# A change to a kernel

A Trainium2 kernel in raw Bass. Each change is traced through the code before it is run; then its result is given, and at the end why.

## The inputs

From the reference program:

~~~python
D_MODEL = 1024
BATCH = 1
SEQ = 1024
DEPTH = 1
DEC_BATCH = 1
DEC_SEQ = 64
PAST_LEN = 512
CHUNK = 64
D_CONV = 1024
CONV_W = 3
N_HEADS = 16
N_KV_HEADS = 4
HEAD_DIM = 64
GQA_GROUP = N_HEADS // N_KV_HEADS
WINDOW = 128
WINDOW_CHUNKS = WINDOW // CHUNK
ROPE_THETA = 10000.0
ATTN_SCALE = HEAD_DIM ** -0.5
N_EXPERTS = 64
TOP_K = 8
N_EXPERT_GROUPS = 8
TOPK_GROUPS = 4
D_EXPERT = 256
D_SHARED = 256
ROUTED_SCALE = 2.5
DISPATCH_BLOCK = 128
EPS = 1e-6
Q_DIM = N_HEADS * HEAD_DIM
KV_DIM = N_KV_HEADS * HEAD_DIM
SPLITS = (D_CONV, D_CONV, D_CONV, Q_DIM, KV_DIM, KV_DIM, D_MODEL, D_MODEL)
D_IN = sum(SPLITS)
kernel_name = 'hybrid_stream_conv_swa_moe_step'
_drawn_inputs = setup_inputs
def setup_inputs(seed: int = 0) -> dict:
    key = jax.random.key(seed)
    ks = jax.random.split(key, 24)
    def nrm(k, shape, s):
        return jax.random.normal(k, shape, jnp.float32) * s
    L = DEPTH
    return {
        'x_prompt': nrm(ks[0], (BATCH, SEQ, D_MODEL), 1.0),
        'x_sample': nrm(ks[1], (DEC_BATCH, DEC_SEQ, D_MODEL), 1.0),
        'cache_k': nrm(ks[2], (L, DEC_BATCH, WINDOW, N_KV_HEADS, HEAD_DIM), 1.0),
        'cache_v': nrm(ks[3], (L, DEC_BATCH, WINDOW, N_KV_HEADS, HEAD_DIM), 1.0),
        'state_conv': nrm(ks[4], (L, DEC_BATCH, CONV_W - 1, D_CONV), 1.0),
        'c_prompt': nrm(ks[5], (BATCH, D_MODEL), 1.0),
        'c_sample': nrm(ks[6], (DEC_BATCH, D_MODEL), 1.0),
        'w_ada': nrm(ks[7], (L, D_MODEL, 6 * D_MODEL), 0.5 * D_MODEL ** -0.5),
        'b_ada': nrm(ks[8], (L, 6 * D_MODEL), 0.02),
        'w_in': nrm(ks[9], (L, D_MODEL, D_IN), D_MODEL ** -0.5),
        'w_conv': nrm(ks[10], (L, CONV_W, D_CONV), CONV_W ** -0.5),
        'w_conv_out': nrm(ks[11], (L, D_CONV, D_MODEL), D_CONV ** -0.5),
        'w_attn_o': nrm(ks[12], (L, Q_DIM, D_MODEL), Q_DIM ** -0.5),
        'attn_sinks': nrm(ks[13], (L, N_HEADS), 0.5),
        'w_mix_out': nrm(ks[14], (L, D_MODEL, D_MODEL), D_MODEL ** -0.5),
        'w_router': nrm(ks[15], (L, D_MODEL, N_EXPERTS), D_MODEL ** -0.5),
        'router_bias': nrm(ks[16], (L, N_EXPERTS), 0.01),
        'w_exp_gate': nrm(ks[17], (L, N_EXPERTS, D_MODEL, D_EXPERT), D_MODEL ** -0.5),
        'w_exp_up': nrm(ks[18], (L, N_EXPERTS, D_MODEL, D_EXPERT), D_MODEL ** -0.5),
        'w_exp_down': nrm(ks[19], (L, N_EXPERTS, D_EXPERT, D_MODEL), D_EXPERT ** -0.5),
        'w_sh_gate': nrm(ks[20], (L, D_MODEL, D_SHARED), D_MODEL ** -0.5),
        'w_sh_up': nrm(ks[21], (L, D_MODEL, D_SHARED), D_MODEL ** -0.5),
        'w_sh_down': nrm(ks[22], (L, D_SHARED, D_MODEL), D_SHARED ** -0.5),
        'final_gain': 1.0 + nrm(ks[23], (D_MODEL,), 0.02),
    }
def setup_inputs(seed=0):
    import zlib
    import numpy as np
    out = dict(_drawn_inputs(seed))
    spreads = {}
    factors = {'attn_sinks': 8.0, 'final_gain': 2.904}
    for name, (base, spread) in spreads.items():
        noise = np.random.default_rng([zlib.crc32(name.encode()), seed]).standard_normal(out[name].shape)
        drawn = base * np.exp(spread * noise) if base else spread * noise
        out[name] = __import__('jax').numpy.asarray(drawn.astype(out[name].dtype))
    for name, factor in factors.items():
        out[name] = (out[name] * factor).astype(out[name].dtype)
    return out
~~~

## The kernel

This version passes the check below. Parts that the changes do not touch are left out, as marked.

~~~python
import numpy as np
import concourse.bass as bass
from concourse import mybir
from contextlib import ExitStack
F32 = mybir.dt.float32
F32R = mybir.dt.float32r
BF16 = mybir.dt.bfloat16
I32 = mybir.dt.int32
ALU = mybir.AluOpType
ACT = mybir.ActivationFunctionType
AX = mybir.AxisListType
P = 128
D = 1024
KT = D // P
# ... lines 15 to 17 left out
NT = -(-TOK // P)
PAST = 512
CHUNK = 64
WINDOW = 128
NQ, NKV, HD = 16, 4, 64
HALF = HD // 2
SCALE = HD ** -0.5
NE, TOPK, NG, GS, TOPG = 64, 8, 8, 8, 4
# ... lines 26 to 44 left out
C_ID = 0
# ... lines 46 to 86 left out
def rows_of(t):
    return P if t < NT - 1 else TOK - (NT - 1) * P
ROUNDS = [(k, 0, x) for k in range(KT) for x in range(2)] + [(k, 1, 0) for k in range(KT)]
class Program:
    def __init__(self, nc, I, O):
        self.nc, self.I, self.O = nc, I, O
# ... lines 93 to 104 left out
    def kept_sem(self, name):
        return self.top.enter_context(self.nc.semaphore(name))
# ... lines 107 to 135 left out
            self.con = self.sb("con", [P, C_END])
# ... lines 137 to 207 left out
    def front(self):
        nc, I = self.nc, self.I
        S = self.sem
# ... lines 211 to 226 left out
        with ExitStack() as st:
            sb = lambda n, s, d=F32: st.enter_context(nc.sbuf_tensor(n, s, d))
            ps = lambda n, s, d=F32: st.enter_context(nc.psum_tensor(n, s, d))
# ... lines 230 to 246 left out
            x, xn, junk = work[:, 0:3, :], work[:, 3:5, :], self.n1_junk
            ss, m, r, ri = (sb(f"n1_{n}", [P, NT]) for n in ("ss", "m", "r", "ri"))
# ... lines 249 to 257 left out
            pt = [ps(f"qk_pt{i}", [P, 4, P]) for i in range(2)]
# ... lines 259 to 262 left out
            with nc.Block() as block:
                @block.sync
                def _(sp):
                    self.clear_old(sp)
                    def step(s):
# ... lines 268 to 273 left out
                        for half in range(2):
                            at = rnd * 2048 + half * 1024
                            sp.dma_start(ring_half(s, half), w_ada[k][:, at:at + 1024]).then_inc(sem, 16)
# ... lines 277 to 417 left out
                def _(dve):
                    link = self.link_of(dve, "dve")
                    def norm(t):
                        R = rows_of(t)
                        dve.wait_ge(sq, t + 1)
                        dve.tensor_scalar(m[:R, t:t + 1], ss[:R, t:t + 1], 1.0 / D, EPS, ALU.mult, ALU.add).then_inc(ms, 1)
# ... lines 424 to 438 left out
                    def row(rnd):
                        dve.wait_ge(ada_step, (rnd + 1) * KT)
                        dve.scalar_tensor_tensor(mrow[:, rnd, :], pm[:, :], one[:, rnd:rnd + 1], mrow[:, rnd, :],
                                                 ALU.add, ALU.add).then_inc(row_done, 1)
                    def rope(u):
# ... lines 444 to 449 left out
                        halves = lambda v: v[:R, 0:nh * HD].rearrange("p (h s d) -> p h s d", s=2, d=HALF)
# ... lines 451 to 517 left out
                    for h in range(2):
                        half = slice(h * CHUNK, (h + 1) * CHUNK)
# ... lines 520 to 524 left out
                def _(act):
# ... lines 526 to 529 left out
                    act.dma_start(self.con[:, :], I["con"]).then_inc(self.loaded_con, 16)
# ... lines 531 to 549 left out
                    def values(u):
# ... lines 551 to 554 left out
                        if t >= NT - 2:
                            act.copy(vkeep[:R, t - NT + 2, :], v).then_inc(vst, 1)
# ... lines 557 to 575 left out
                    def split_w(cb):
                        act.wait_ge(w_loaded, 16 * (cb + 1))
                        for k in range(KT):
# ... lines 579 to 582 left out
                            act.copy(w[0][:, k, :], raw[:, k, :]).then_inc(w_hi, 1)
# ... lines 584 to 604 left out
                    act.copy(kT[:, :, SEQ:SEQ + WINDOW], pt[NU % 2][:, :, :]).then_inc(q_ev, 1)
    def attention(self):
        nc, I = self.nc, self.I
        S = self.sem
# ... lines 609 to 627 left out
        with ExitStack() as st:
            sb = lambda n, s, d=F32: st.enter_context(nc.sbuf_tensor(n, s, d))
            ps = lambda n, s, d=F32: st.enter_context(nc.psum_tensor(n, s, d))
# ... lines 631 to 640 left out
            pt = sb("at_pt", [P, 2, 2, 384])
# ... lines 642 to 644 left out
            with nc.Block() as block:
# ... lines 646 to 660 left out
                def _(pe):
                    def scores(u):
# ... lines 663 to 666 left out
                        for i in (0, 2, 1, 3):
                            half, g = slice(i // 2 * HD, i // 2 * HD + HD), hf * 2 + i % 2
# ... lines 669 to 672 left out
                    def transposes(u):
# ... lines 674 to 678 left out
                        for h in range(2):
                            if w == 3 * CHUNK:
                                pair = pr[:, u % 2, 2 * h:2 * h + 2, :].rearrange("p a k -> p (a k)")
# ... lines 682 to 710 left out
                def _(dve):
                    link = self.link_of(dve, "dve")
                    def head(u):
# ... lines 714 to 720 left out
                        dve.tensor_tensor(ds_[:, b2, :], sink[:, hf * 4:hf * 4 + 4], nm[:, b2, :], ALU.add).then_inc(mx, 1)
# ... lines 722 to 737 left out
                def _(act):
# ... lines 739 to 751 left out
                    def evac(u):
# ... lines 753 to 758 left out
                        act.copy(pt[rows, u % 2, :, cols], pT[rows, :, cols]).then_inc(ev, 1)
# ... lines 760 to 773 left out
    def conv_branch(self):
        nc, I, O = self.nc, self.I, self.O
        S = self.sem
# ... lines 777 to 786 left out
        with ExitStack() as st:
            sb = lambda n, s, d=F32: st.enter_context(nc.sbuf_tensor(n, s, d))
            ps = lambda n, s, d=F32: st.enter_context(nc.psum_tensor(n, s, d))
# ... lines 790 to 807 left out
            with nc.Block() as block:
# ... lines 809 to 854 left out
                def _(act):
                    def split(i, jj):
                        act.wait_ge(w_loaded[jj % 3], i * 32 + (jj // 3 * 16 + 16))
                        act.copy(wp[jj % 3][0][:, :, :], w[jj % 3][:, :, :]).then_inc(w_hi, 1)
                    def step(i, last):
                        for jj in range(6):
                            s = jj // 3
                            act.wait_ge(job, i * 6 + (jj + 1))
                            if jj % 3 == 0:
                                act.wait_ge(x_read, i * 2 + (s + 1))
                                act.copy(cb[s][:, 0:2 * WIDE].rearrange("p (c n) -> p c n", n=WIDE), ph[(3 * s) % 2][:, 0:2, 0:WIDE])
                                act.copy(cb[s][:, 2 * WIDE:TOK], ph[(3 * s) % 2][:, 2, 0:TOK - 2 * WIDE]).then_inc(c_read, 1)
# ... lines 867 to 875 left out
                    act.copy(trow[:, :], ph[0][0:32, 0, 0:P]).then_inc(tail_ev, 1)
# ... lines 877 to 897 left out
                        def link(ins):
                            count[0] += 1
                            ins.then_inc(own, 1)
                            dve.wait_ge(own, i * PER + count[0])
# ... lines 902 to 937 left out
    def branch(self, name, gate_at, out_name, x32, x_hi, x_lo):
        nc, I = self.nc, self.I
        S = self.sem
# ... lines 941 to 955 left out
        with ExitStack() as st:
            sb = lambda n, s, d=F32: st.enter_context(nc.sbuf_tensor(n, s, d))
            ps = lambda n, s, d=F32: st.enter_context(nc.psum_tensor(n, s, d))
# ... lines 959 to 965 left out
            with nc.Block() as block:
# ... lines 967 to 1003 left out
                def _(pe):
                    with pe.Fori(0, KT) as i:
                        for o, (v, read) in enumerate(((h, sig), (x, y))):
                            pe.wait_ge(read, i + 1)
                            pe.wait_ge(w_hi, i * 2 + (o + 1))
                            for k, pw, px in ROUNDS:
                                if (k, pw) == (0, 1):
                                    pe.wait_ge(w_lo, i * 2 + (o + 1))
                                if o and (pw, px) == (0, 0):
                                    pe.wait_ge(x_lo_done, k + 1)
                                for c, (a, b) in enumerate(THIRDS):
                                    last = pe.matmul(ph[o][:, c, 0:b - a], wp[o][pw][:, k, :], v[px][:, k, a:b],
                                                     start=(k, pw, px) == ROUNDS[0], stop=(k, pw, px) == ROUNDS[-1])
                            last.then_inc(job, 1)
                @block.scalar
                def _(act):
                    def split(o, i):
                        act.wait_ge(loaded, i * 80 + (o * 64 + 16) if first else i * 32 + (o * 16 + 16))
                        act.copy(wp[o][0][:, :, :], w[:, :, :]).then_inc(w_hi, 1)
# ... lines 1023 to 1034 left out
                    for k in range(KT):
                        act.copy(x[0][:, k, :], x32[:, k, :]).then_inc(x_hi_done, 1)
# ... lines 1037 to 1041 left out
                def _(dve):
# ... lines 1043 to 1046 left out
                    def step(i, last):
# ... lines 1048 to 1057 left out
                        else:
                            last_part.then_inc(summed, 1)
                            dve.wait_ge(summed, i + 1)
                            dve.tensor_tensor(dst, dst, t[:, :], ALU.add).then_inc(y, 1)
# ... lines 1062 to 1072 left out
    def mix_and_route(self):
        nc, I = self.nc, self.I
        S = self.sem
        w_loaded, bc_loaded, x_loaded = self.mix_w_loaded, self.mix_bc_loaded, self.mix_x_loaded
        wr_loaded, mixed, x2_done, sq, ms, rt, h2_ready, t_done, t_ev, lg, sig = map(
# ... lines 1078 to 1080 left out
        bias_l, chosen, mask_ready, ranked, counted, size_ready, size_rows, order_ready, order_rows, nblk_ready, less_ready, start_done, \
            cmp_ready, eb_done, hot, hot_used = map(
                S, ("rt_bias", "rt_chosen", "rt_mask", "rt_ranked", "rt_counted", "rt_size_ready", "rt_size_rows", "rt_order_ready",
                    "rt_order_rows", "rt_nblk", "rt_less", "rt_start", "rt_cmp", "rt_eb", "rt_hot", "rt_hot_used"))
        order_known = S("rt_order_known")
        self.first_w = [self.kept_sem(f"ex_w{i}") for i in range(3)]
        self.rows_gathered = [self.kept_sem(f"ex_rows_gathered{i}") for i in range(2)]
        sx_hi, sx_lo, sw_hi, sw_lo, places, cleared, equal = map(
            S, ("sh_x_hi", "sh_x_lo", "sh_w_hi", "sh_w_lo", "rt_places", "rt_cleared", "rt_equal"))
        sh_down_loaded = S("sh_w_down")
        sh_loaded, sh_prod, sh_sig, sh_gated, sh_done = map(S, ("sh_w", "sh_prod", "sh_sig", "sh_gated", "sh_done"))
        con, mT = self.con, self.mT
        h2T = mT
        place_x = self.place_x
        RING = 16
# ... lines 1096 to 1100 left out
        m_hi, m_lo, w_hi, w_lo = map(S, ("mx_m_hi", "mx_m_lo", "mx_w_hi", "mx_w_lo"))
# ... lines 1102 to 1106 left out
        with ExitStack() as st:
            sb = lambda n, s, d=F32: st.enter_context(nc.sbuf_tensor(n, s, d))
            ps = lambda n, s, d=F32: st.enter_context(nc.psum_tensor(n, s, d))
# ... lines 1110 to 1112 left out
            def room(*shape):
                n = int(np.prod(shape))
                v = self.mix_room[:, used[0]:used[0] + n]
                used[0] += n
                return v
            def little(n):
                v = self.w_ahead[:, :, :].rearrange("p k n -> p (k n)")[:, used[2]:used[2] + n]
                used[2] += n
                return v
# ... lines 1122 to 1125 left out
            x2_flat = room(2, D)
# ... lines 1127 to 1129 left out
            wg_r = self.oT_lo[:, :, :].rearrange("p k n -> p (k n)")[:, wg_at:wg_at + KT * DSH].rearrange("p (k n) -> p k n", n=DSH)
            wg = room(KT, DSH).rearrange("p (k n) -> p k n", n=DSH)
            score = room(NT, NE).rearrange("p (t e) -> p t e", e=NE)
            wr = little(KT * NE).rearrange("p (k n) -> p k n", n=NE)
            wd = room(2, NE).rearrange("p (t n) -> p t n", n=NE)
            wu_r = self.alias("sh_wu_r", [P, KT, DSH], F32R)
            wu = sb("sh_wu", [P, KT, DSH])
            sh_w = ((sh_hi[:, 0], wg_r), (sh_hi[:, 1], wu_r))
            s_ = after_mix(2 * CH).rearrange("p (a n) -> p a n", n=CH)
            bc, x = self.mix_bc, self.mix_x
            hp = self.alias("rt_hot", [P, RING, P], F32R)
            h2 = sb("mx_h2b", [P, 2, D])
            ss, m, r, ri = (sb(f"mx_{n}", [P, NT]) for n in ("ss", "m", "r", "ri"))
            bias = little(NE)
            biased = little(NE)
            top = sb("rt_top", [P, NG, 8])
            gsc, gbest, grep, gneg = (sb(f"rt_{n}", [P, NG]) for n in ("gsc", "gbest", "grep", "gneg"))
            masked = little(NE)
            best = sb("best", [P, 8])
            rest = little(NE)
# ... lines 1150 to 1177 left out
            pm = [ps(f"mx_pm{i}", [P, 2, 512]) for i in range(2)]
            pt = ps("mx_pt", [P, 2, 512])
            pl = [ps(f"mx_pl{i}", [P, 512]) for i in range(2)]
            ptb, small = pl[0][:, 0:NCOL], pl[1]
# ... lines 1182 to 1188 left out
            pblk = pt[0:1, 1, 128:128 + 2 * NBP].rearrange("p (a n) -> p a n", a=2)
            rank = lambda t: pt[:, t // 8, t % 8 * NE:(t % 8 + 1) * NE]
            ph = lambda q: pm[(q + 1) % 2]
            with nc.Block() as block:
                @block.sync
                def _(sp):
                    self.clear_old(sp)
                    sp.dma_start(wr[:, :, :], I["w_router"][0].rearrange("(k p) n -> p k n", p=P)).then_inc(wr_loaded, 16)
                    sp.dma_start(bias[:, :], I["router_bias"][0].partition_broadcast(P)).then_inc(bias_l, 16)
                    def stores(t):
                        R = rows_of(t)
# ... lines 1200 to 1203 left out
                    def weights(t):
                        R = rows_of(t)
                        sp.wait_ge(chosen, t + 1)
                        sp.dma_start(self.h2_rows[t * P:t * P + R, D:D + NE], wd[:R, t % 2, :]).then_inc(wd_stored[t % 2], 16)
                    for t in range(NT):
                        R = rows_of(t)
# ... lines 1210 to 1243 left out
                def _(pe):
                    def mix(t):
                        R = rows_of(t)
# ... lines 1247 to 1249 left out
                        for k, pw, px in ROUNDS:
                            if t == 0 and (pw, px) == (0, 0):
                                pe.wait_ge(w_hi, k + 1)
                            if (k, pw, px) == (0, 0, 1):
                                pe.wait_ge(m_lo, t + 1)
                            if t == 0 and pw:
                                pe.wait_ge(w_lo, k + 1)
                            for h in range(2):
                                last = pe.matmul(pm[t % 2][:R, h, :], m_split[px][:, t % 2, k, 0:R], w_split[pw][:, k, h * 512:(h + 1) * 512],
                                                 start=(k, pw, px) == ROUNDS[0], stop=(k, pw, px) == ROUNDS[-1])
                        last.then_inc(mixed, 1)
                    def trans(t):
                        R = rows_of(t)
                        pe.wait_ge(h2_ready, t + 1)
                        if t:
                            pe.wait_ge(t_ev, t)
                        for k in range(KT):
                            last = pe.transpose(pt[:, k // 4, (k % 4) * P:(k % 4) * P + R],
                                                h2[:R, t % 2, k * P:(k + 1) * P], self.ident[:R, :R])
                        last.then_inc(t_done, 1)
                    def logits(t):
                        R = rows_of(t)
                        pe.wait_ge(t_ev, t + 1)
                        pe.wait_ge(wr_loaded, 16)
                        if t >= 2:
                            pe.wait_ge(sig, t - 1)
                        for k in range(KT):
                            last = pe.matmul(pl[t % 2][:R, 0:NE], h2T[:, k, t * P:t * P + R], wr[:, k, :],
                                             start=(k == 0), stop=(k == KT - 1))
                        last.then_inc(lg, 1)
                    def unit(q):
                        c, f = units[q]
                        pe.wait_ge(x2_done, NT - 1 + q)
                        pe.wait_ge(sh_loaded, 32)
                        for half, v in enumerate((wg, wu)):
                            for k in range(KT):
                                last = pe.matmul(ph(q)[:, half, 0:CH], v[:, k, f * P:(f + 1) * P], h2T[:, k, c * CH:(c + 1) * CH],
                                                 start=(k == 0), stop=(k == KT - 1))
                        last.then_inc(sh_prod, 1)
                    def half_unit(q, half):
                        c, f = units[q]
                        if half == 0:
                            pe.wait_ge(sh_done, q - 1)
                            pe.wait_ge(sx_lo, c)
                            pe.wait_ge(sw_lo, 2 * f + 2)
                        for k in range(KT):
                            for pw, px in PASSES:
                                last = pe.matmul(ph(q)[:, half, 0:CH], sh_w[half][pw][:, k, f * P:(f + 1) * P],
                                                 x_split[px][:, k, (c - 1) * CH:c * CH],
                                                 start=(k == 0 and (pw, px) == PASSES[0]), stop=(k == KT - 1 and (pw, px) == PASSES[-1]))
                        if half:
# ... lines 1301 to 1307 left out
                    for t in range(NT):
                        mix(t)
                        if t:
                            trans(t - 1)
                        if t >= 2:
                            logits(t - 2)
                    logits(NT - 2)
                    unit(0)
                    trans(NT - 1)
                    logits(NT - 1)
                    unit(1)
                    pe.wait_ge(mask_ready, 1)
                    for t in range(NT):
# ... lines 1321 to 1328 left out
                    pe.matmul(prow[:, :], bcol[:, :], con[0:NE, C_ID:C_ID + NE], start=True, stop=True).then_inc(size_rows, 1)
# ... lines 1330 to 1333 left out
                    pe.matmul(porow[:, :], bcol[:, :], con[0:NE, C_ID:C_ID + NE], start=True, stop=True).then_inc(order_rows, 1)
# ... lines 1335 to 1346 left out
                def _(act):
                    link = self.link_of(act, "act")
                    def evac(t):
                        R = rows_of(t)
                        act.wait_ge(t_done, t + 1)
                        for h in range(2):
                            last = act.copy(h2T[:, 4 * h:4 * h + 4, t * P:t * P + R],
                                            pt[:, h, :].rearrange("p (k n) -> p k n", n=P)[:, :, 0:R])
                        last.then_inc(t_ev, 1)
                    def sigmoid(t):
                        R = rows_of(t)
                        act.wait_ge(lg, t + 1)
                        act.activation(score[:R, t, :], pl[t % 2][:R, 0:NE], ACT.Sigmoid).then_inc(sig, 1)
                    def gate(q):
# ... lines 1361 to 1364 left out
                    def split_m(t):
                        R = rows_of(t)
                        if t >= 2:
                            act.wait_ge(mixed, t - 1)
                        act.copy(m_split[0][:, t % 2, :, 0:R], mT[:, :, t * P:t * P + R]).then_inc(m_hi, 1)
                    split_m(0)
                    act.wait_ge(w_loaded, 16)
                    for k in range(KT):
                        act.copy(w_split[0][:, k, :], w[:, k, :]).then_inc(w_hi, 1)
                    split_m(1)
                    for t in range(NT):
                        R = rows_of(t)
                        act.wait_ge(x2_done, t + 1)
                        if t >= 2:
                            act.wait_ge(h2_stored[t % 2], 16 * (t // 2))
                            act.wait_ge(t_done, t - 1)
                        link(act.activation(h2[:R, t % 2, :], x2[:R, t % 2, :], ACT.Square, accum_out=ss[:R, t:t + 1]))
# ... lines 1382 to 1390 left out
                    def shared_x_hi(c):
                        act.copy(x_split[0][:, :, (c - 1) * CH:c * CH], h2T[:, :, c * CH:(c + 1) * CH]).then_inc(sx_hi, 1)
                    def valued(t):
                        act.wait_ge(equal, t + 1)
                        v = hc[:, t % 2 * TOPK:(t % 2 + 1) * TOPK, :]
                        act.activation(v, v.bitcast(F32), ACT.Copy, scale=con[:, C_VAL + t * TOPK:C_VAL + t * TOPK + 1]).then_inc(hot, 1)
                    sigmoid(NT - 2)
                    act.wait_ge(mixed, NT)
                    shared_x_hi(1)
                    act.wait_ge(h2_ready, NT)
                    act.wait_ge(sh_loaded, 32)
                    for half, v in enumerate((wg, wu)):
                        act.copy(sh_w[half][0], v[:, :, :]).then_inc(sw_hi, 1)
                    gate(0)
                    evac(NT - 1)
                    sigmoid(NT - 1)
                    gate(1)
                    shared_x_hi(2)
                    act.wait_ge(t_ev, NT)
                    shared_x_hi(3)
# ... lines 1411 to 1429 left out
                def _(dve):
                    link = self.link_of(dve, "dve")
                    def norm(t):
                        R = rows_of(t)
# ... lines 1434 to 1441 left out
                        dve.tensor_tensor(v, v, x[:R, t % 2, :], ALU.add).then_inc(x2_done, 1)
                        dve.wait_ge(sq, t + 1)
                        dve.tensor_scalar(m[:R, t:t + 1], ss[:R, t:t + 1], 1.0 / D, EPS, ALU.mult, ALU.add).then_inc(ms, 1)
                        dve.wait_ge(rt, t + 1)
                        link(dve.reciprocal(ri[:R, t:t + 1], r[:R, t:t + 1]))
# ... lines 1447 to 1449 left out
                        link(dve.scalar_tensor_tensor(h2[:R, t % 2, :], v, ri[:R, t:t + 1], bc[:R, g, 2, :], ALU.mult, ALU.mult))
                        dve.tensor_tensor(h2[:R, t % 2, :], h2[:R, t % 2, :], bc[:R, g, 1, :], ALU.add).then_inc(h2_ready, 1)
                    def choose(t):
                        dve.wait_ge(sig, t + 1)
                        link(dve.tensor_tensor(biased[:, :], score[:, t, :], bias[:, :], ALU.add))
# ... lines 1455 to 1457 left out
                        link(dve.tensor_tensor(gsc[:, :], top[:, :, 0], top[:, :, 1], ALU.add))
# ... lines 1459 to 1462 left out
                        link(dve.tensor_tensor(masked[:, :].rearrange("p (g e) -> p g e", e=GS), biased[:, :].rearrange("p (g e) -> p g e", e=GS),
                                               gneg[:, :].unsqueeze(2).to_broadcast([P, NG, GS]), ALU.add))
# ... lines 1465 to 1471 left out
                        link(dve.tensor_reduce(wsum[:, t:t + 1], v, AX.X, ALU.add))
# ... lines 1473 to 1477 left out
                    def silu(q):
                        c, f = units[q]
                        dve.wait_ge(sh_sig, q + 1)
                        dve.tensor_tensor(s_[:, q % 2, :], s_[:, q % 2, :], ph(q)[:, 0, 0:CH], ALU.mult).then_inc(sh_gated, 1)
                        dve.wait_ge(sh_gated, q + 1)
                        dve.tensor_tensor(a_[:, f, c * CH:(c + 1) * CH], s_[:, q % 2, :], ph(q)[:, 1, 0:CH], ALU.mult).then_inc(sh_done, 1)
                    dve.memset(score[CHUNK:P, NT - 1, :], 0.5)
                    dve.tensor_copy(trih[:, :], con[:, C_TRI:C_TRI + P])
                    dve.memset(oneh[:, :], 1.0)
                    dve.tensor_copy(eh[:, :], con[0:NE, C_ROW:C_ROW + 1]).then_inc(nblk_ready, 1)
                    def split_m(t):
                        R = rows_of(t)
# ... lines 1490 to 1507 left out
                    def shared_x_lo(c):
                        dve.wait_ge(lg, min((c + 1) * CH // P + 1, NT))
                        dve.wait_ge(sx_hi, c)
                        dve.tensor_tensor(x_split[1][:, :, (c - 1) * CH:c * CH], h2T[:, :, c * CH:(c + 1) * CH],
                                          x_split[0][:, :, (c - 1) * CH:c * CH].bitcast(F32), ALU.subtract).then_inc(sx_lo, 1)
                    def shared_w_lo(f):
# ... lines 1514 to 1516 left out
                        for half, v in enumerate((wg, wu)):
                            dve.tensor_tensor(sh_w[half][1][:, :, cols], v[:, :, cols], sh_w[half][0][:, :, cols].bitcast(F32),
# ... lines 1519 to 1526 left out
                    link(dve.tensor_scalar(over[:, :], con[0:NE, C_THR:C_THR + NTHR], cnt[:, 0:1], None, ALU.is_lt))
                    link(dve.tensor_reduce(nblk[:, :], over[:, :], AX.X, ALU.add))
                    link(dve.tensor_scalar(nblk[:, :], nblk[:, :], 1.0, None, ALU.max))
                    link(dve.tensor_scalar(size[:, :], nblk[:, :], float(NE), con[0:NE, C_ROW:C_ROW + 1], ALU.mult, ALU.subtract))
# ... lines 1531 to 1534 left out
                    link(dve.tensor_reduce(rnk[:, :], above[:, :], AX.X, ALU.add))
# ... lines 1536 to 1539 left out
                    dve.tensor_scalar(ohw[:, :], con[0:NE, C_IB:C_IB + NE], ordc[:, 0:1], None, ALU.is_equal).then_inc(order_ready, 1)
# ... lines 1541 to 1544 left out
                    link(dve.tensor_scalar(startr[:, :], psr[:, :], float(-BLK), KEY0, ALU.mult, ALU.add))
                    for t0, t1 in ((0, 8), (8, NT)):
                        last = dve.tensor_tensor(key[:, t0:t1, :], startr[:, :].unsqueeze(1).to_broadcast([P, t1 - t0, NE]),
                                                 pt[:, t0 // 8, 0:(t1 - t0) * NE].rearrange("p (t e) -> p t e", e=NE), ALU.subtract)
# ... lines 1549 to 1553 left out
                    link(dve.tensor_scalar(sloti[:, :], key8[:, :, :].rearrange("p t j -> p (t j)"), -1.0, KEY0, ALU.mult, ALU.add))
# ... lines 1555 to 1559 left out
                    link(dve.tensor_tensor(endc[:, :], startc[:, :], nblk[:, :], ALU.add))
                    link(dve.tensor_scalar(nbi[:, :], pst[0:1, 0:1], 1.0, None, ALU.add))
                    dve.tensor_copy(self.ord_e[:, :], small[0:1, exp_at:exp_at + NE]).then_inc(order_known, 1)
                    link(dve.tensor_scalar(cmpb[:, :], con[0:NE, C_IB:C_IB + NBP], startc[:, 0:1], None, ALU.is_ge))
                    dve.sem_inc(cmp_ready, 1)
                    link(dve.tensor_scalar(cmpe[:, :], con[0:NE, C_IB:C_IB + NBP], endc[:, 0:1], None, ALU.is_ge))
# ... lines 1566 to 1571 left out
                    def one_hots(t):
# ... lines 1573 to 1576 left out
                        dve.tensor_tensor(hp[:, ring, :], con[:, C_IP:C_IP + P].unsqueeze(1).to_broadcast([P, TOPK, P]),
                                          lof[:, each].unsqueeze(2).to_broadcast([P, TOPK, P]), ALU.is_equal)
                        dve.tensor_tensor(hc[:, ring, :], con[:, C_IC:C_IC + NCOL].unsqueeze(1).to_broadcast([P, TOPK, NCOL]),
# ... lines 1580 to 1591 left out
                    link(dve.scalar_tensor_tensor(tabf[:, :], tabf[:, :], -1.0, miss[:, :], ALU.add, ALU.add))
# ... lines 1593 to 1595 left out
                    link(dve.tensor_scalar(ordf[:, :], pblk[:, 0, :], -1.0, None, ALU.add))
# ... lines 1597 to 1600 left out
                    link(dve.tensor_scalar(ordf[:, :], ordf[:, :], 1.0, None, ALU.add))
# ... lines 1602 to 1605 left out
    def experts(self):
        nc, I, O = self.nc, self.I, self.O
        S = self.sem
# ... lines 1609 to 1614 left out
        eps_set, scaled, tail_sum, gated, x3, rt, o_ready = map(
# ... lines 1616 to 1632 left out
        with ExitStack() as st:
            sb = lambda n, s, d=F32: st.enter_context(nc.sbuf_tensor(n, s, d))
            ps = lambda n, s, d=F32: st.enter_context(nc.psum_tensor(n, s, d))
# ... lines 1636 to 1647 left out
            ixx = [sb(f"ex_index_gather{i}", [P, 1], I32) for i in range(2)]
            ixy = [sb(f"ex_index_scatter{i}", [P, 1], I32) for i in range(2)]
# ... lines 1650 to 1662 stand in the diff
            gain, g2b = raw_dn[:, D:2 * D], raw_dn[:, 2 * D:4 * D].rearrange("p (g n) -> p g n", g=2)
            sums = [cb_room[:, t * D:(t + 1) * D] for t in range(NT)]
            out_rows = cb_room[:, NT * D:(NT + 3) * D].rearrange("p (i n) -> p i n", n=D)
            junk = cb_room[:, (NT + 3) * D:(NT + 4) * D]
# ... lines 1667 to 1687 left out
            with nc.Block() as block:
                @block.sync
                def _(sp):
# ... lines 1691 to 1723 left out
                    put(gain, I["final_gain"].partition_broadcast(P))
# ... lines 1725 to 1731 left out
                    for t in range(NT):
                        R = rows_of(t)
                        sp.dma_start(sums[t][:R, :], self.sum_rows[0][t * P:t * P + R, :]).then_inc(sum_loaded[t], 16)
                    for t in range(NT):
                        R = rows_of(t)
                        dst = O["y_prompt"][0, t * P:(t + 1) * P, :] if t < NT - 1 else O["y_sample"][0]
                        sp.wait_ge(o_ready, t + 1)
                        sp.dma_start(dst, out_rows[:R, t % 3, :]).then_inc(o_stored[t % 3], 16)
# ... lines 1740 to 1742 left out
                def _(pool):
# ... lines 1744 to 1750 left out
                    def scatter(o, b, landed_before, value, index_value):
# ... lines 1752 to 1755 left out
                        pool.indirect_dma_start(self.sum_rows[o], bass.IndirectOffsetOnAxis(ap=ixy[o][:, 0:1], axis=0),
                                                y[o][:, :, :].rearrange("p a n -> p (a n)"), None,
                                                bounds_check=TOK - 1, oob_is_err=False,
                                                compute_op=ALU.add).then_inc(y_stored[o], 16)
# ... lines 1760 to 1801 left out
                    def add_odd(t):
                        R = rows_of(t)
                        pool.wait_ge(sum_loaded[t], 16)
                        pool.dma_start(sums[t][:R, :], self.sum_rows[1][t * P:t * P + R, :], accum_op=ALU.add).then_inc(odd_added[t], 16)
# ... lines 1806 to 1808 left out
                    for t in range(NT):
                        if t + ODD_AHEAD < NT:
                            add_odd(t + ODD_AHEAD)
                        v = sums[t][:rows_of(t), :]
                        pool.wait_ge(odd_added[t], 16)
                        pool.tensor_tensor(v, v, g2b[:rows_of(t), int(t == NT - 1), :], ALU.mult).then_inc(gated, 1)
                @block.tensor
                def _(pe):
                    m = pairs_of(pe)
                    def rows(o, landed, lo_value):
                        pe.wait_ge(rows_gathered[o], landed)
                        for r in range(2):
                            if lo_value is not None:
                                pe.wait_ge(x_lo, lo_value + r)
                            for k in range(4):
                                last = pe.transpose(pt[r][:, k, :], xr_k[o][:, 4 * r + k, :], self.ident)
                            last.then_inc(transposed, 1)
                    def gates(b, ordinal, slot):
                        for k in range(KT):
# ... lines 1828 to 1831 left out
                            for a, c in PASSES:
                                w = wgu[c][:, bass.ds(slot, 1), k, :].rearrange("p s n -> p (s n)")
                                last = pe.matmul(pgu[:, :], xT[a][:, k, :], w, start=(k == 0 and (a, c) == PASSES[0]),
# ... lines 1835 to 1841 left out
                    def downs(b, ordinal):
                        slot = ordinal % 2
                        pe.wait_ge(h_lo, b + 3)
                        for j in range(2):
                            pe.wait_ge(dn_lo, ordinal * 2 + (j + 1))
                            pe.wait_ge(y_ready, b * 2 + (j + 5))
                            for f in range(NF):
                                for a, c in PASSES:
                                    w = wdn[c][:, bass.ds(slot, 1), f * D + j * 512:f * D + (j + 1) * 512].rearrange("p s n -> p (s n)")
                                    last = pe.matmul(py[j][:, :], hT[a][:, f, :], w, start=(f == 0 and (a, c) == PASSES[0]),
                                                     stop=(f == NF - 1 and (a, c) == PASSES[-1]))
                            last.then_inc(down, 1)
                    def last_sums(t):
                        R = rows_of(t)
                        pe.wait_ge(scaled, 2 if t == NT - 1 else 1)
# ... lines 1857 to 1863 stand in the diff
                            for f in range(NF):
                                pe.matmul(psum[t % 4][j][:R, :], a_[:, f, t * P:t * P + R], wd[:, f, cols[j]], start=(f == 0), stop=False)
                        if t < NT - 1:
                            pe.wait_ge(x2_loaded[t], 16)
                        for j in range(2):
                            last = pe.matmul(psum[t % 4][j][:R, :], self.ident[:R, :R], x2[t][:R, cols[j]], start=False, stop=True)
# ... lines 1870 to 1894 left out
                def _(act):
                    m = pairs_of(act)
                    def split_gu(ordinal, slot):
                        act.wait_ge(w_loaded[0], ordinal * 16 + 16)
                        act.wait_ge(w_loaded[1], ordinal * 16 + 16)
                        for q in range(NQ4):
                            act.copy(gu_piece(0, slot, q), gu_raw(slot, q)).then_inc(gu_hi, 1)
                    def split_dn(ordinal, slot):
                        act.wait_ge(w_loaded[2], ordinal * 16 + 16)
                        for j in range(2):
                            act.copy(dn_piece(0, slot, j), dn_raw(slot, j)).then_inc(dn_hi, 1)
                    def columns(b):
                        for r in range(2):
                            act.wait_ge(transposed, b * 2 + (r + 1))
                            act.copy(xT[0][:, 4 * r:4 * r + 4, :], pt[r][:, :, :]).then_inc(x_hi, 1)
                    def first_split():
                        act.wait_ge(w_loaded[0], 16)
                        act.wait_ge(w_loaded[1], 16)
                        for q in range(NQ4):
                            act.copy(gu_piece(0, 0, q), gu_raw(0, q)).then_inc(gu_hi, 1)
                            if q == 0:
                                columns(0)
                    def y_out(o, b, landed):
                        act.wait_ge(y_stored[o], landed)
                        for j in range(2):
                            act.wait_ge(down, b * 2 + (j + 5))
                            act.copy(y[o][:, j, :], py[j][:, :]).then_inc(y_ready, 1)
                    def sigmoid(b):
                        act.wait_ge(gate_up, b + 1)
                        act.activation(s_[:, :], pgu[:, 0:DE], ACT.Sigmoid).then_inc(sig_done, 1)
                    def hiddens(b):
                        act.wait_ge(h_transposed, b + 1)
                        act.copy(hT[0][:, :, :], ph[:, :, :]).then_inc(h_hi, 1)
# ... lines 1928 to 1955 left out
                    link = self.link_of(act, "act")
                    act.wait_ge(eps_set, 1)
# ... lines 1958 to 1964 stand in the diff
                    m = pairs_of(dve)
                    def split_gu(ordinal, slot):
# ... lines 1967 to 1975 left out
                    def columns(b):
                        for r in range(2):
                            dve.wait_ge(x_hi, b * 2 + (r + 1))
                            dve.tensor_tensor(xT[1][:, 4 * r:4 * r + 4, :], pt[r][:, :, :], xT[0][:, 4 * r:4 * r + 4, :].bitcast(F32),
                                              ALU.subtract).then_inc(x_lo, 1)
                    def silu(b):
                        dve.wait_ge(sig_done, b + 1)
                        dve.wait_ge(weights, b + 1)
                        dve.scalar_tensor_tensor(s_[:, :], s_[:, :], place_w[:, bass.ds(b, 1)], pgu[:, 0:DE],
                                                 ALU.mult, ALU.mult).then_inc(silu_done, 1)
                        dve.wait_ge(silu_done, b + 1)
                        dve.tensor_tensor(s_[:, :], s_[:, :], pgu[:, DE:2 * DE], ALU.mult).then_inc(hidden, 1)
# ... lines 1988 to 2023 left out
                    def out(t):
                        R = rows_of(t)
                        dve.wait_ge(rt, t + 1)
# ... lines 2027 to 2033 stand in the diff
                    dve.tensor_tensor(wd_prompt[:, :, :], sh_wd[:, :, :], gate[0], ALU.mult).then_inc(scaled, 1)
                    dve.wait_ge(scaled, 1)
                    dve.tensor_tensor(sh_wd[:, :, :], sh_wd[:, :, :], gate[1], ALU.mult).then_inc(scaled, 1)
                    for t in range(NT):
                        R = rows_of(t)
                        v = sums[t][:R, :]
# ... lines 2040 to 2046 stand in the diff
                    out(NT - 1)
_OUTS = [("y_prompt", (1, SEQ, D)), ("y_sample", (1, DEC, D)), ("prompt_conv", (1, 1, 2, D)),
         ("prompt_k", (1, 1, WINDOW, NKV, HD)), ("prompt_v", (1, 1, WINDOW, NKV, HD)),
         ("sample_conv", (1, 1, 2, D)), ("sample_k", (1, 1, WINDOW, NKV, HD)), ("sample_v", (1, 1, WINDOW, NKV, HD))]
def kernel(**inputs):
# ... lines 2052 to 2057 left out
    inputs["con"] = constants()
# ... lines 2059 to 2066 left out
~~~

## The check

Each version is built for the chip and then run in the instruction-level simulator with its race detector on. The run must end, and the outputs must be finite and agree with the reference within bounds. A version can fail by a data race, a semaphore race, a deadlock, NaN or inf, wrong values, a read of memory that it has not written, or a refusal by the build. The simulator fills memory that was never written with NaN and refuses most reads of bytes that still belong to an earlier tile.

## Change 1, to the kernel above

~~~diff
--- before.py
+++ after.py
@@ -1650,13 +1650,15 @@
             ss, r, ri = (sb(f"cb_{n}", [P, NT]) for n in ("ss", "r", "ri"))
             eps = sb("cb_eps", [P, 1])
             landed = sb("ex_landed", [1, 2])
+            with ExitStack() as pairs:
+                x3_rows = [pairs.enter_context(nc.psum_tensor(f"cb_x3_{i}", [P, D], F32)) for i in range(4)]
             pt = [ps(f"ex_pt{i}", [P, 4, P]) for i in range(2)]
             pgu = ps("ex_pgu", [P, 2 * DE])
+            ph_bank = ps("ex_ph", [P, 512])
             py = [ps(f"ex_py{j}", [P, 512]) for j in range(2)]
-            ph_bank = ps("ex_ph", [P, 512])
             ph = ph_bank[:, 0:NF * P].rearrange("p (f n) -> p f n", f=NF)
             ptail = [ps(f"cb_p{j}", [P, 512]) for j in range(2)]
-            psum = [[v[:, :, :].rearrange("p a n -> p (a n)") for v in pt]] + [[v[:, :] for v in pair] for pair in ((pgu, ph_bank), ptail, py)]
+            psum = [[v[:, j * 512:(j + 1) * 512] for j in range(2)] for v in x3_rows]
             raw_gu = stage_gu[:, :, :].rearrange("p s n -> p (s n)")
             raw_dn = stage_dn[:, :, :].rearrange("p s n -> p (s n)")
             x2 = [raw_gu[:, t * D:(t + 1) * D] for t in range(NT - 1)] + [raw_dn[:, 0:D]]
@@ -1857,7 +1859,7 @@
                         if t == 3:
                             pe.wait_ge(y_ready, m * 4 + 6)
                         if t >= 4:
-                            pe.wait_ge(x3, t - 3)
+                            pe.wait_ge(o_ready, t - 3)
                         wd = sh_wd if t == NT - 1 else wd_prompt
                         cols = [slice(j * 512, (j + 1) * 512) for j in range(2)]
                         for j in range(2):
@@ -1958,7 +1960,7 @@
                     for t in range(NT):
                         R = rows_of(t)
                         act.wait_ge(x3, t + 1)
-                        link(act.activation(junk[:R, :], sums[t][:R, :], ACT.Square, accum_out=ss[:R, t:t + 1]))
+                        link(act.activation(junk[:R, :], x3_rows[t % 4][:R, :], ACT.Square, accum_out=ss[:R, t:t + 1]))
                         act.activation(r[:R, t:t + 1], ss[:R, t:t + 1], ACT.Sqrt, bias=eps[:R, 0:1], scale=1.0 / D).then_inc(rt, 1)
                 @block.vector
                 def _(dve):
@@ -2027,7 +2029,7 @@
                         link(dve.reciprocal(ri[:R, t:t + 1], r[:R, t:t + 1]))
                         if t >= 3:
                             dve.wait_ge(o_stored[t % 3], 16 * (t // 3))
-                        dve.scalar_tensor_tensor(out_rows[:R, t % 3, :], sums[t][:R, :], ri[:R, t:t + 1], gain[:R, :],
+                        dve.scalar_tensor_tensor(out_rows[:R, t % 3, :], x3_rows[t % 4][:R, :], ri[:R, t:t + 1], gain[:R, :],
                                                  ALU.mult, ALU.mult).then_inc(o_ready, 1)
                     dve.wait_ge(ahead, 16 * 4)
                     gate = [g2b[:, g, :].unsqueeze(1).to_broadcast([P, NF, D]) for g in range(2)]
@@ -2040,7 +2042,7 @@
                         dve.wait_ge(gated, t + 1)
                         dve.wait_ge(tail_sum, t + 1)
                         for j in range(2):
-                            last = dve.tensor_tensor(v[:, j * 512:(j + 1) * 512], v[:, j * 512:(j + 1) * 512], psum[t % 4][j][:R, :], ALU.add)
+                            last = dve.tensor_tensor(psum[t % 4][j][:R, :], v[:, j * 512:(j + 1) * 512], psum[t % 4][j][:R, :], ALU.add)
                         last.then_inc(x3, 1)
                         if t:
                             out(t - 1)
~~~

### Trace

1. The hunks, in order.
   - Allocation: four `x3_rows` tensors, `[P, D]` fp32, are entered on a stack `pairs` that closes at once. `ph_bank` moves ahead of `py`. `psum` becomes halves of `x3_rows`.
   - PE: for `t >= 4` the wait goes from `x3` to `o_ready`, with value `t - 3`.
   - ACT: Square reads `x3_rows[t % 4]` instead of `sums[t]`.
   - DVE `out`: input is `x3_rows[t % 4]` instead of `sums[t]`.
   - DVE sum: output goes to `psum[t % 4][j]` in place; `sums` is only read.

2. Space and addresses. One `[P, 1024]` fp32 tensor is 4096 bytes per partition, two banks, so four fill all 8 banks. They are released before `pt` is allocated. The eight later tensors are one bank each: pt0, pt1, pgu, ph, py0, py1, ptail0, ptail1. With stack reuse from the same start, `x3_rows[0]` covers pt, `[1]` covers pgu and ph, `[2]` covers py0 and py1, `[3]` covers ptail. The move of `ph_bank` is what makes pgu and ph adjacent. Space closes at 16 KiB; the aliasing is plainly intended.

3. Did the order of pairs survive? The old list was `pt`, `(pgu, ph_bank)`, `ptail`, `py`: index 2 was ptail and index 3 was py. The new index 2 is py and index 3 is ptail. The two have changed places. Which guard belonged to py?

4. That guard is `if t == 3: pe.wait_ge(y_ready, m * 4 + 6)`, an unchanged context line. Test the count. `downs(b)` waits `y_ready` at `b * 2 + (j + 5)` before writing `py[j]`; for the last trip of m pairs, b = 2m-1, the values are 4m+3 and 4m+4. `y_out(2m-1, ...)` waits `down` at 4m+3 and 4m+4, then its two copies each increment `y_ready`. With the final value 4m+6, those two copies supply 4m+5 and 4m+6. Thus PE's last wait inside `downs` does not cover the last copies out of py; only the `t == 3` wait does.

5. Tail by hand.
   - t=0 writes pt and t=1 writes pgu/ph, as before.
   - t=2 now issues `pe.matmul(psum[2][j][:R, :], a_..., start=(f == 0), stop=False)` into py0 and py1. The printed waits before it are `scaled >= 1` and, from earlier tiles, `x2_loaded[0]` and `[1]`; `x2_loaded[2]` comes after the first matmuls of t=2.
   - t=3 waits for 4m+6, then writes ptail, which needed no such wait.

6. Does another wait carry the order? `scaled` is raised by DVE after `ahead` reaches 64 and after its weight multiply, which involves `sh_wd` and `g2b`. Nothing printed in that chain waits for ACT's `y_ready`. The loads behind `x2_loaded` go into `raw_gu`, staging for gate/up weights; their issuing lines are left out, but that memory has no py reader. Scatter completion is behind `sum_loaded` and `gated`, which only Pool and DVE wait on before `x3`, and PE first waits on their product at t=4. `y_out` itself starts with `act.wait_ge(y_stored[o], landed)`, so its copies may wait for a scatter while PE continues. The order ACT read of py before PE write is therefore missing. The Trainium skill's PSUM page states that TensorE writing while ScalarE reads one bank and quadrant is a collision, and that the engines need a semaphore guard by bank. This is a fault.

7. PE reuse at t=4: `o_ready >= 1` means `out(0)` has finished. `out(0)` waits `rt >= 1`, which follows ACT's Square of tile 0. At t=8, `o_ready >= 5` covers `out(4)`. Both readers are covered, including the DVE sum before `x3`. Deadlock? `out(0)` follows `x3` of t=1, which needs `tail_sum` 2, supplied by PE at t=1. At t=8 `out(4)` needs tile 5, already issued. This closes.

8. ACT and DVE on the new rows. Square waits `x3 >= t + 1`, and `last.then_inc(x3, 1)` follows both halves on DVE's queue. While DVE sums t+1 or reads t-1, the pairs differ modulo 4, so no bank is shared with ACT's tile t. `out(t)` waits `rt`, so it does not read along with Square of the same tile.

9. Operands. The DVE sum has one PSUM input and one SBUF input, within the PSUM page's limit of one tensor from PSUM; the output is fp32. `out` takes one PSUM input, with `gain` in SBUF. Matmul outputs are 512 fp32, one bank each. Every byte of `[:R, :]` is written by the j=0 and j=1 matmuls and the sum before reading. For the last tile, R=64 throughout. Legal.

10. `o_ready` now has PE as another waiter beside SP; one engine increments it in order, so its count is unambiguous.

11. Weighing: the accumulator reuse is sound, but swapping py into index 2 leaves `y_ready` one tile late. PE can overwrite py while ACT still copies the last block's result. Wrong scatter values could follow, but the unordered PSUM access is met first, so the forecast is a data race.

Verdict before the run: it fails with a data race (chance of passing: 7 in 100).

### Result

The version failed with a data race.

~~~text
PsumBankConflict: PSUM bank conflict (core 0): PE WRITE(cb_x3_2) and the earlier Activation READ(ex_py0) both use PSUM bank 4, partitions 0-31, and nothing orders them: the earlier instruction is Activation instruction #1570 and engine PE is only synchronized with Activation instructions through #1569.
Prior Instruction I-9334 : ACT TensorCopy wait:S[ex_down]>=R[Activation_tmp_9331] out=[dt.float32@ex_y1_set:[[1024, 128], [1, 512]]] in=[dt.float32@ex_py0_set:[[512, 128], [1, 512]]]  update:S[ex_y_ready]++1
Current Instruction I-8846 :  PE Matmult wait:S[cb_scaled]>=1 out=[dt.float32@cb_x3_2_set:[[1024, 128], [1, 512]]] in=[dt.float32@cb_room_set+13312:[[15360, 128], [1, 512]], dt.float32@shared_set+256:[[4224, 128], [1, 128]]] start_tensor_calc=True stop_tensor_calc=False tile_size=(128, 128) tile_position=(0, 0) 
~~~

## Trying a fix

Steps 3 to 6 found this fault. The message's `cb_x3_2` is `x3_rows[2]`, written by the t=2 matmul in PSUM bank 4. `ex_py0` is what `y_out` copies. PE is ordered only through Activation #1569, while that copy is #1570; the `y_ready` guard still stands at t=3.

~~~diff
--- before.py
+++ after.py
@@ -1656,7 +1656,7 @@
             pgu = ps("ex_pgu", [P, 2 * DE])
             ph_bank = ps("ex_ph", [P, 512])
+            ptail = [ps(f"cb_p{j}", [P, 512]) for j in range(2)]
+            ph = ph_bank[:, 0:NF * P].rearrange("p (f n) -> p f n", f=NF)
             py = [ps(f"ex_py{j}", [P, 512]) for j in range(2)]
-            ph = ph_bank[:, 0:NF * P].rearrange("p (f n) -> p f n", f=NF)
-            ptail = [ps(f"cb_p{j}", [P, 512]) for j in range(2)]
             psum = [[v[:, j * 512:(j + 1) * 512] for j in range(2)] for v in x3_rows]
             raw_gu = stage_gu[:, :, :].rearrange("p s n -> p (s n)")
~~~

With `ptail` allocated before `py`, `x3_rows[2]` covers the tail-only banks and `x3_rows[3]` covers `py`, so the existing wait for `m * 4 + 6` precedes the first write there. The total stays eight banks, and no semaphore count changes. The remaining risk is a second fault hidden behind the first, in the new PSUM reads or in the `o_ready` reuse at t >= 4; steps 7 to 9 make both look sound. Chance of passing: 90 in 100.

The patched version passed the check.

The run confirms that the new order of allocation closes the race and that no second fault follows under this check; the version was not run on a chip. The patch cures the fault and gives up no part of the change: tile 2 still needs no wait for `y_ready`. The new PSUM readers and the `o_ready` wait passed together with it, so neither is proven alone. The guard was another place to mend: with the allocation left as it was, a wait for `m * 4 + 6` at `t == 2` would also put the last copies out of `py` before PE's first write there. That form was not run.

## Why change 1 failed

TensorE and ScalarE may not touch one PSUM bank and quadrant at once, so a semaphore must order them. The rule is in the message and in the Trainium skill's PSUM page, which has an overlap raise `PSUM_COLLISION` and the read mostly return wrong data. An early PE write would also replace the result before it is copied. Before the change `py` was fourth in `psum`, behind the `t == 3` wait.

The trace in hindsight. Steps 3 to 5 decided it, and they hold: the two pairs that changed places, the last waits against 4m+6, and tile 2 writing py before the `t == 3` wait.

The message settles two things that the trace inferred: the stack reuse of step 2 and the missing order of step 6.

Step 4 took b = 2m-1 as the last trip from loop lines left out, and step 6 rested on printed lines only. The race that was found fits both. The reuse judged sound in steps 7 to 9 is not contradicted: the patched version keeps those hunks and passed.

To carry over. When PSUM rows are re-laid over earlier tensors by allocation order, map each row index to the banks it covers and check that every wait tied to one loop index still stands before the first write to the bank it guarded.
